# A change to a kernel

A Trainium2 kernel in raw Bass. Each change is traced through the code before it is run; then its result is given, and at the end why.

## The inputs

From the reference program:

~~~python
D_MODEL = 1024
BATCH = 1
SEQ = 512
DEPTH = 2
GRID_W = 64
EPS = 1e-6
Q_BLOCK = 128
ROPE_THETA = 10000.0
NEG_INF = -1e30
N_GROUPS = 4
GROUP_WIDTH = D_MODEL // N_GROUPS
MIX_WIDTH = N_GROUPS * GROUP_WIDTH
D_FF = 256 * ((8 * D_MODEL // 3 + 255) // 256)
NA_HEAD_DIM = 64
NA_HEADS = GROUP_WIDTH // NA_HEAD_DIM
NA_KH = 8
NA_KW = 16
MLA_HEADS = 4
MLA_V = GROUP_WIDTH // MLA_HEADS
MLA_NOPE = 64
MLA_ROPE = 32
MLA_Q_RANK = D_MODEL // 4
MLA_KV_RANK = D_MODEL // 8
DIFF_HEADS = 4
DIFF_V = GROUP_WIDTH // DIFF_HEADS
DIFF_QK = DIFF_V // 2
GQA_HEADS = 4
GQA_KV_HEADS = 2
GQA_DIM = GROUP_WIDTH // GQA_HEADS
T5_BUCKETS = 32
T5_MAX_DIST = 128
A_IN = 3 * NA_HEADS * NA_HEAD_DIM
B_IN = MLA_Q_RANK + MLA_KV_RANK + MLA_ROPE
C_IN = 3 * DIFF_HEADS * DIFF_V
D_IN = (GQA_HEADS + 2 * GQA_KV_HEADS) * GQA_DIM
IN_WIDTH = A_IN + B_IN + C_IN + D_IN
IN_SPLITS = [A_IN, A_IN + B_IN, A_IN + B_IN + C_IN]
DEPTH_2 = 1
D_MIX = D_MODEL
D_GROUP = D_MIX // 4
HEAD_DIM = 64
def setup_inputs(seed=0):
    out = dict(first_inputs(seed))
    for name, value in second_inputs(seed + 1).items():
        if name != "x":
            out[name + "_2"] = value
    return out
def setup_inputs(seed=0):
    import zlib
    import numpy as np
    out = dict(_drawn_inputs(seed))
    spreads = {}
    factors = {'na_q_norm': 2.801,
     'na_k_norm': 3.006,
     'mla_q_lat_norm': 3.06,
     'mla_q_norm': 3.273,
     'mla_k_norm': 2.911,
     'diff_q_norm': 3.804,
     'diff_k_norm': 3.815,
     'gqa_q_norm': 3.039,
     'b_forget_2': 46.28,
     'rwkv_w2_2': 8.0,
     'rwkv_a0_2': 4.501,
     'rwkv_a2_2': 4.441,
     'rwkv_ln_g_2': 5.867,
     'rwkv_ln_b_2': 8.0,
     'lru_conv_b_2': 4.053,
     'lru_b_a_2': 64.0,
     'lru_b_x_2': 50.524}
    for name, (base, spread) in spreads.items():
        noise = np.random.default_rng([zlib.crc32(name.encode()), seed]).standard_normal(out[name].shape)
        drawn = base * np.exp(spread * noise) if base else spread * noise
        out[name] = jnp.asarray(drawn.astype(out[name].dtype))
    for name, factor in factors.items():
        out[name] = (out[name] * factor).astype(out[name].dtype)
    return out
~~~

## The kernel

This version passes the check below. Parts that the changes do not touch are left out, as marked.

~~~python
from contextlib import ExitStack
import numpy as np
import concourse.bass as bass
from concourse import mybir
F32 = mybir.dt.float32
F32R = mybir.dt.float32r
ALU = mybir.AluOpType
ACT = mybir.ActivationFunctionType
AX = mybir.AxisListType
P = 128
D = 1024
S = 512
DEPTH = 2
# ... lines 14 to 16 left out
G = D // 4
F = 256 * ((8 * D // 3 + 255) // 256)
KD = D // P
KF = F // P
# ... lines 21 to 38 left out
PW = 256
PAN = KD * PW
KH = KF // 2
N_HALF = KH + KD
N_FFN = 2 * N_HALF
IN_CHUNKS = [(c, min(PW, IN_W - c)) for c in range(0, IN_W, PW)]
N_PROJ = len(IN_CHUNKS) * T
PAN_IN = N_FFN
PAN_LAT = PAN_IN + len(IN_CHUNKS)
PAN_OUT = PAN_LAT + 1
# ... lines 49 to 55 stand in the diff
                  ("diff_k_norm", 1), ("diff_subln", 1), ("na_beta", 2), ("mla_beta", 2), ("gqa_beta", 2)):
    COLS[_name] = sum(n for _, n in COLS.values()), _n
N_COLS = sum(n for _, n in COLS.values())
ROWS = {}
for _name, _n in (("mla_q_norm", QKD), ("mla_k_norm", QKD), ("gqa_q_norm", HD), ("gqa_k_norm", HD),
                  ("diff_lambda", 4 * DQK), ("lambda_init", 1), ("one_less_init", 1)):
    ROWS[_name] = sum(n for _, n in ROWS.values()), _n
N_ROWS = sum(n for _, n in ROWS.values())
# ... lines 64 to 80 left out
assert PAIRS[0] % 2 == 1
# ... lines 82 to 99 left out
TURNS = ([("na", t, None) for t in range(T)] + [("lat", t, EVERY * t) for t in range(T)] +
# ... lines 101 to 103 left out
TURNS.sort(key=lambda x: -1 if x[2] is None else x[2])
N_TURNED = len(TURNS)
TURN_FREED = {"up": "up", "na": "turn", "lat": "turn", "diff": "turn", "gqa": "turn", "mla": "turn"}
N_TP = sum(TURN_FREED.get(k) == "turn" for k, _, _ in TURNS)
TURNS_BY_STEP = {}
for _n, (_, _, _at) in enumerate(TURNS):
    TURNS_BY_STEP.setdefault(_at, []).append(_n)
assert ML_TURN + EVERY * (2 * T - 1) + 1 <= MIX_END["gqa"] and EVERY * (2 * T - 1) + 1 <= MIX_END["na"]
assert all(len({TURNS[n][0] for n in x}) == 1 for at, x in TURNS_BY_STEP.items() if at is not None)
def nth(step, first, every, n):
    k, rest = divmod(step - first, every)
# ... lines 115 to 117 left out
def turns_freed(n):
    kinds = [TURN_FREED.get(k, "y") for k, _, _ in TURNS[0:n + 1]]
# ... lines 120 to 125 left out
SB_AT = FORGET + HEADS
# ... lines 127 to 132 left out
IN2_PANELS = ([[(a * G, G)] for a in range(4)] + [[(SB_AT + a * G, G)] for a in range(4)] +
              [[(RW_AT + a * G, G)] for a in range(3)] + [[(LORA_AT, 2 * RW_LORA), (FORGET, P - 2 * RW_LORA)]] +
              [[(a, G)] for a in (RG_AT, LX_AT, LG_AT)])
PAN2_OUT = len(IN2_PANELS)
# ... lines 137 to 147 left out
for _name, _n in (("final_g_2", KD), ("rwkv_mu_2", 7), ("rwkv_w0_2", 2), ("rwkv_a0_2", 2),
                  ("rwkv_k_k_2", 2), ("rwkv_k_a_2", 2), ("rwkv_r_k_2", 2), ("lru_conv_w_2", 2 * CONV_W),
                  ("lru_conv_b_2", 2), ("lru_b_a_2", 2), ("lru_b_x_2", 2), ("lru_lambda_2", 2), ("b_forget_2", 1)):
    COLS2[_name] = sum(n for _, n in COLS2.values()), _n
N_COLS2 = sum(n for _, n in COLS2.values())
# ... lines 153 to 171 left out
def at_layer(l, per_layer, n):
    return l * per_layer + n
def build_program(nc, A, out):
    ctx = ExitStack()
    with ctx:
# ... lines 177 to 185 left out
        xT = sb("xT", [P, KD, S])
        h_hi_at = place[0]
        h_hi = sb("h_hi", [P, KD, S], F32R)
        h_lo_at = place[0]
        h_lo = sb("h_lo", [P, KD, S], F32R)
# ... lines 191 to 209 left out
        first_gain = sb("first_gain", [P, KD])
# ... lines 211 to 234 left out
        x_gain = mix_rows[:, 0:2, :]
        sq_sum, rstd = mix_rows[:, 2, :], mix_rows[:, 3, :]
        sq_row, diag = probs, probsT[:, 0, :]
# ... lines 238 to 242 left out
        SCORE, TURNED, MIXED, MISC = 0, 2, 4, 6
        def col(name, j=0, n=1):
            a = COLS[name][0] + j
            return cols[:, a:a + n]
        def mix_gain(mixer, j):
            return col("diff_subln") if mixer == "diff" else col(mixer + "_beta", j)
        def operand(l, c):
            return at_layer(l, 3 * KD, c * KD)
        OPERAND_2 = DEPTH * 3 * KD
# ... lines 252 to 256 left out
        gain_loaded = sem("gain_loaded")
# ... lines 258 to 265 left out
        x_ready = sem("x_ready")
        sq_ready = sem("sq_ready")
# ... lines 268 to 270 left out
        sq_added = sem("sq_added")
        diag_ready = sem("diag_ready")
        spread_done = sem("spread_done")
        gain_ready = sem("gain_ready")
        h_hi_ready = sem("h_hi_ready")
        h_ready = sem("h_ready")
# ... lines 277 to 451 left out
        def hid_at(l, f, half):
            return at_layer(l, 2 * KF, (f - 1) * KF + half * KH)
# ... lines 454 to 457 left out
        def _(sp):
# ... lines 459 to 470 left out
            def load_down(l, f, i, half, d, more=0):
                take(l, i, more)
                w = w_down[f][l].rearrange("(k p) n -> p k n", p=P)
                for a, b in ((0, KH // 2), (KH // 2, KH)):
                    sp.dma_start(raw[:, i % 2, a * P:b * P].rearrange("p (k n) -> p k n", k=b - a),
                                 w[:, half * KH + a:half * KH + b, bass.ds(d * P, P)]).then_inc(raw_loaded[i % 2], 16)
            def load_columns(l, i, w, pieces):
                take(l, i)
                n = sum(m for _, m in pieces)
# ... lines 480 to 487 left out
            def load_ffn(l, f):
                for half in range(2):
                    first = ffn_first(f, half)
                    with sp.Fori(0, KH // 2) as i:
                        for c in range(2):
                            load_gate_up(l, f, first + c, i * 2 + half * KH + c, i)
                    load_gate_up(l, f, first + KH - 1, half * KH + KH - 1)
                    with sp.Fori(0, KD // 2) as i:
                        for c in range(2):
                            load_down(l, f, first + KH + c, half, i * 2 + c, i)
            with sp.Fori(0, DEPTH) as l:
                load_ffn(l, 1)
                for n, piece in enumerate(IN_CHUNKS):
                    load_columns(l, PAN_IN + n, A["w_in"], [piece])
# ... lines 502 to 508 left out
            def load_columns2(n, w, pieces):
                load_columns(DEPTH, n, w, pieces)
            for n, pieces in enumerate(IN2_PANELS):
                if n == 2:
                    sp.wait_ge(x_ready, 4 * DEPTH + 1)
# ... lines 514 to 529 left out
        def _(pool):
            pool.dma_start(first_gain[:, :], A["first_gain"][0]).then_inc(gain_loaded, 16)
            pool.dma_start(cols2[:, :], A["cols2"]).then_inc(cols2_loaded, 16)
            pool.wait_ge(const_loaded, 64)
            def add_squares(n):
                for k in range(1, KD):
                    if k > 1:
                        pool.drain()
                    pool.wait_ge(sq_ready, n * KD + k + 1)
                    pool.tensor_tensor(sq_sum, sq_row[:, 0, :] if k == 1 else sq_sum, sq_row[:, k % 2, :], ALU.add)\
                        .then_inc(sq_added, 1)
            with pool.Fori(0, DEPTH) as l:
                pool.wait_ge(x_ready, at_layer(l, 4, 1))
                pool.dma_start(cols[:, :], A["cols"][l]).then_inc(layer_loaded, 16)
                pool.dma_start(rows[:, :], A["rows"][l].partition_broadcast(P)).then_inc(layer_loaded, 16)
                pool.dma_start(na_bias[:, :, :], A["na_rel"][l]).then_inc(layer_loaded, 16)
                add_squares(at_layer(l, 4, 0))
                pool.wait_ge(layer_loaded, at_layer(l, 48, 48))
                nb = na_bias[:, :, :].rearrange("p h (m c) -> p (h m) c", c=GRID_W)
                pool.tensor_tensor(nb, nb, na_mask[:, :].unsqueeze(1).to_broadcast([P, HEADS * NA_M, GRID_W]),
# ... lines 550 to 559 stand in the diff
            pe.wait_ge(const_loaded, 64)
            for k in range(KD):
                if k >= 4:
                    pe.wait_ge(x_copied, k - 3)
                for t in range(T):
                    last = pe.transpose(bank[k % 4][:, t * P:(t + 1) * P], x_tok[:, t, k * P:(k + 1) * P], ident[:, :])
                last.then_inc(x_turned, 1)
            def root_sums(n, spread_too=True):
                pe.wait_ge(ones_ready, 1)
                pe.wait_ge(sq_added, (n + 1) * (KD - 1))
                for t in range(T):
                    last = pe.matmul(bank[MISC][:, t:t + 1], sq_sum[:, t * P:(t + 1) * P], ones[:, 0:1], start=True, stop=True)
# ... lines 572 to 580 left out
            def product(to, left, right, n, ready=None):
                for k in range(n):
                    if ready is not None:
                        pe.wait_ge(h_ready, ready + k + 1)
# ... lines 585 to 588 left out
            def h_parts(cut=slice(None)):
                return [lambda k, x=x: x[:, k, cut] for x in (h_hi, h_lo)]
            def w_parts(i, k, n, cut, a=0):
                return [lambda k_, x=x: x[:, k_, cut] for x in parts(i, k, n, a)]
            def split(l, i, more=0):
                pe.wait_ge(split_ready[i % 2], used(l, i, more) + 2)
            def gate_up(l, i, b, g, more=0, ready=None):
                split(l, i, more)
# ... lines 597 to 601 left out
            def down(l, i, b, d, hid_count, more=0):
                split(l, i, more)
                pe.wait_ge(hid_ready, hid_count)
                pe.wait_ge(down_added, d + 1)
                product(bank[MIXED + b][:, :], w_parts(i, KH, P, slice(None)),
                        [lambda k, x=x: x[:, k, :] for x in (hid_hi, hid_lo)], KH).then_inc(down_done, 1)
            def ffn(l, f):
                c = 0 if f == 1 else 2
                n_norm = at_layer(l, 4, c)
                for half in range(2):
                    first, g = ffn_first(f, half), hid_at(l, f, half)
                    if half == 0:
                        gate_up(l, first, 0, g, ready=operand(l, c))
                        root_sums(n_norm)
                    with pe.Fori(0, KH // 2) as i:
                        for c in range(2):
                            j = c + 1 - half
                            gate_up(l, first + j, j % 2, g + i * 2 + j, i)
                    if half == 1:
                        gate_up(l, first + KH - 1, 0, g + KH - 1)
                    d = down_at(l, f, half)
                    with pe.Fori(0, KD // 2) as i:
                        for c in range(2):
                            down(l, first + KH + c, c, d + i * 2 + c, g + KH, i)
            def project(l):
                for n, (a, w) in enumerate(IN_CHUNKS):
                    i = PAN_IN + n
# ... lines 629 to 631 left out
                    split(l, i)
                    for t in range(T):
# ... lines 634 to 636 left out
                        product(bank[m % 4][:, 0:w], h_parts(slice(t * P, (t + 1) * P)), w_parts(i, KD, w, slice(None)), KD,
                                operand(l, 1) if m == 0 else None).then_inc(proj_done, 1)
                    if n == 0:
                        root_sums(at_layer(l, 4, 1), False)
            def turn(l, n):
                kind, t, _ = TURNS[n]
# ... lines 643 to 655 left out
                elif kind == "mla":
# ... lines 657 to 766 left out
            def turn_tokens(n, parts):
                if n >= 2:
                    if 4 <= n - 2 < 12:
                        pe.wait_ge(turn2_copied, n - 2 - 4 + 1)
                    else:
                        pe.wait_ge(y_split, at_layer(DEPTH, 2 * len(MIXERS), n - 2 + 1))
# ... lines 773 to 1000 left out
            project_out(DEPTH, PAN2_OUT, at_layer(DEPTH, 2 * len(MIXERS), 6), out2_done, out2_added, 0)
            root_sums(4 * DEPTH + 1)
            pe.wait_ge(x_ready, 4 * DEPTH + 3)
            for t in range(T):
                for half in range(2):
# ... lines 1006 to 1008 left out
                    for j in range(4):
                        last = pe.transpose(bank[m % 4][:, j * P:(j + 1) * P], xT[:, half * 4 + j, t * P:(t + 1) * P],
                                            ident[:, :])
                    last.then_inc(y_turned, 1)
        @block.scalar
        def _(act):
            def split(l, i, n, more=0):
# ... lines 1016 to 1022 stand in the diff
                        act.copy(h_hi[:, k, :], x_gain[:, k % 2, :]).then_inc(h_hi_ready, 1)
                    if k >= 2:
                        act.wait_ge(sq_added, n * (KD - 1) + max(k - 2, 1))
                    act.activation(sq_row[:, k % 2, :], xT[:, k, :], ACT.Square).then_inc(sq_ready, 1)
# ... lines 1027 to 1030 left out
            def norm_root(n):
                act.preload_act_table_set("natural_log_exp_and_others")
                act.wait_ge(mean_ready, n + 1)
                inverse_root(rstd_tok[:, :], mean_sq[:, :]).then_inc(rstd_ready, 1)
            def gate_up(l, g, b, at):
                act.wait_ge(gate_scaled, g + 1)
                act.activation(silu[:, b, :], silu[:, b, :], ACT.Silu).then_inc(silu_ready, 1)
            def hid_part(g, b, at):
# ... lines 1039 to 1045 stand in the diff
                    first, g = ffn_first(f, half), hid_at(l, f, half)
                    if half == 0:
                        norm_root(n_norm)
                    def tile(j, i, next_):
                        at = bass.ds(i * (2 * S) + j * S, S) if i is not None else slice(j * S, (j + 1) * S)
                        turn_ = 0 if i is None else i * 2
                        more = 0 if i is None else i
                        gate_up(l, g + turn_ + j, j % 2, at)
                        split(l, first + j + 2, next_, more)
                        hid_part(g + turn_ + j, j % 2, at)
                    tile(0, None, PAN)
                    with act.Fori(0, (KH - 3) // 2) as i:
                        for j in (1, 2):
                            tile(j, i, PAN)
                    for j in (KH - 2, KH - 1):
                        tile(j, None, KH * P)
                    d = down_at(l, f, half)
                    with act.Fori(0, KD // 2 - 1) as i:
                        for c in range(2):
                            act.wait_ge(down_done, d + i * 2 + c + 1)
                            split(l, first + KH + c + 2, KH * P, i)
                    for c in range(2):
# ... lines 1068 to 1075 stand in the diff
                for n, (a, w) in enumerate(IN_CHUNKS):
                    for t in range(T):
                        m = n * T + t
                        act.wait_ge(proj_done, at_layer(l, N_PROJ, m + 1))
                        act.activation(proj[:, t, a:a + w], bank[m % 4][:, 0:w], ACT.Copy, scale=rstd_tok[:, t:t + 1])\
                            .then_inc(proj_copied, 1)
                    if n + 2 < len(IN_CHUNKS):
                        split(l, PAN_IN + n + 2, KD * IN_CHUNKS[n + 2][1])
# ... lines 1084 to 1091 left out
            def out_splits(l, first, done, count, after):
                for c in range(D // PW + 2):
                    if c >= 2:
                        act.wait_ge(done, count + (c - 1) * (PW // P))
                    if c < D // PW:
                        split(l, first + c, PAN)
                    elif after is not None:
                        split(l, after + c - D // PW, PAN)
            def squares(l, g):
                order = list(GROUPS).index(g)
                a, n = GROUPS[g][0][0], sum(x[2] * x[3] for x in GROUPS[g])
# ... lines 1103 to 1111 left out
            def turn_copy(l, n):
                kind, t, _ = TURNS[n]
                act.wait_ge(turned, at_layer(l, N_TURNED, n + 1))
                whole = bank[MISC + n % 2]
                if kind == "up":
                    a, w = ((MQ_AT, HEADS * QKD), (KV_AT, HEADS * P))[t % 2]
                    act.copy(proj[:, t // 2, a:a + w], whole[:, 0:w]).then_inc(up_copied, 1)
                    return
                b = whole[:, :].rearrange("p (j s) -> p j s", j=4)
                cut = slice(t * P, (t + 1) * P)
                if kind == "lat":
                    for j in range(2):
                        act.activation(lat_T[:, j, cut], b[:, j, :], ACT.Copy, scale=col("mla_q_lat_norm", j))
                    last = act.activation(lat_T[:, 2, cut], b[:, 2, :], ACT.Copy, scale=col("mla_kv_lat_norm"))
                elif kind == "gqa":
                    last = act.copy(qk_T[:, GQ_T:GQ_T + 3, cut], b[:, 0:3, :])
                elif kind == "mla":
                    o = ML_T + HEADS * (t % 2)
                    last = act.copy(qk_T[0:QKD, o:o + HEADS, t // 2 * P:(t // 2 + 1) * P], b[0:QKD])
                else:
                    o = NA_T if kind == "na" else DF_T
                    act.activation(qk_T[:, o:o + 2, cut], b[:, 0:2, :], ACT.Copy, scale=col(kind + "_q_norm"))
                    last = act.activation(qk_T[:, o + 2:o + 4, cut], b[:, 2:4, :], ACT.Copy, scale=col(kind + "_k_norm"))
                last.then_inc(turn_copied, 1)
            def attention(l):
                act.wait_ge(lam_dots, at_layer(l, 1, 1))
                act.activation(lam[:, 0:2], lam[:, 0:2], ACT.Exp).then_inc(lam_exps, 1)
                for step in range(N_U + GN_COPY + 1):
                    for n, mixer in enumerate(MIXERS):
                        if step == MIX_END[mixer] + GN_COPY:
                            for j in range(2):
                                m = turn_at("y " + mixer, j)
                                act.wait_ge(turned, at_layer(l, N_TURNED, m + 1))
                                act.activation(h_hi[:, 2 * MIX_AT[mixer] + j, :], bank[MISC + m % 2][:, :], ACT.Copy,
# ... lines 1146 to 1166 left out
                    if step == ML_ROOT:
                        act.wait_ge(lat_mean, at_layer(l, 1, 1))
                        inverse_root(lat_rs[:, :, :], lat_ms[:, :, :]).then_inc(lat_root, 1)
                    for n, mixer in enumerate(MIXERS):
# ... lines 1171 to 1181 stand in the diff
                attention(l)
# ... lines 1183 to 1189 stand in the diff
                return KD * sum(w for _, w in IN2_PANELS[n])
            def project2():
                norm_root(4 * DEPTH)
                act.drain()
                for m, (n, kind, at, t) in enumerate(IN2_STEPS):
# ... lines 1195 to 1198 left out
                    if (m + 1 == N_IN2 or IN2_STEPS[m + 1][0] != n) and n + 2 < len(IN2_PANELS):
                        split(DEPTH, n + 2, in2_width(n + 2))
# ... lines 1201 to 1243 left out
            def lru_first_parts():
                for ct in range(2):
                    act.wait_ge(lru_done, ct + 1)
                    act.copy(h_hi[:, 6 + ct, :], lru_a[:, ct, :]).then_inc(lru_hi, 1)
# ... lines 1248 to 1320 left out
            def mixed_copies(m, k):
                for j in range(2):
                    act.wait_ge(turn2, m + j + 1)
                    act.copy(h_hi[:, k + j, :], bank[MISC + (m + j) % 2][:, :]).then_inc(y_hi_ready, 1)
            def rwkv():
# ... lines 1326 to 1333 left out
                for c in range(T):
# ... lines 1335 to 1339 left out
                            act.wait_ge(level_u[par], c * LEVELS + v + 1)
                            act.copy(level_U[:, o], bank[LEVEL_U[par]][:, o]).then_inc(level_u_ready[par], 1)
                    act.wait_ge(wu_done, c + 1)
                    act.copy(w_T, bank[4][:, 0:G])
# ... lines 1344 to 1351 stand in the diff
            silu_gates()
            act.preload_act_table_set("natural_log_exp_and_others")
            forget_logs()
            fox()
# ... lines 1356 to 1362 left out
            out_splits(DEPTH, PAN2_OUT, out2_done, 0, None)
            norm_in(4 * DEPTH + 1)
            norm_root(4 * DEPTH + 1)
        @block.vector
        def _(dve):
# ... lines 1368 to 1372 left out
            for k in range(KD):
                dve.wait_ge(x_turned, k + 1)
                last = dve.tensor_copy(xT[:, k, :], bank[k % 4][:, :])
                last.then_inc(x_copied, 1)
            dve.drain()
            dve.nop().then_inc(x_ready, 1)
            def split(l, i, n, more=0):
# ... lines 1380 to 1398 stand in the diff
                dve.wait_ge(rstd_ready, n + 1)
                for t in range(T):
                    last = dve.tensor_scalar(diag[:, t * P:(t + 1) * P], ident[:, :], rstd_tok[:, t:t + 1], None, ALU.mult)
                last.then_inc(diag_ready, 1)
                if spread_too:
                    dve.wait_ge(spread_done, n + 1)
# ... lines 1405 to 1415 stand in the diff
            def hidden(l, g, b, at, next_):
                dve.wait_ge(gate_up_done, g + 1)
                dve.tensor_tensor(silu[:, b, :], bank[2 * b][:, :], rstd, ALU.mult).then_inc(gate_scaled, 1)
                dve.wait_ge(silu_ready, g + 1)
                dve.tensor_tensor(hid_full[:, b, :], silu[:, b, :], bank[2 * b + 1][:, :], ALU.mult).then_inc(pair_free, 1)
                dve.drain()
                dve.tensor_tensor(hid_full[:, b, :], hid_full[:, b, :], rstd, ALU.mult).then_inc(hid_whole, 1)
                next_()
# ... lines 1424 to 1433 stand in the diff
                        norm_root(n_norm)
                    def tile(j, i, next_):
                        at = bass.ds(i * (2 * S) + j * S, S) if i is not None else slice(j * S, (j + 1) * S)
                        turn_ = 0 if i is None else i * 2
                        more = 0 if i is None else i
                        hidden(l, g + turn_ + j, j % 2, at, lambda: split(l, first + j + 2, next_, more))
                    tile(0, None, PAN)
                    with dve.Fori(0, (KH - 3) // 2) as i:
                        for j in (1, 2):
                            tile(j, i, PAN)
                    for j in (KH - 2, KH - 1):
                        tile(j, None, KH * P)
                    d = down_at(l, f, half)
                    def add(c, i):
                        turn_ = KD - 2 if i is None else i * 2
                        dve.wait_ge(down_done, d + turn_ + c + 1)
                        x = x_flat[:, bass.ds(i * (2 * S) + c * S, S)] if i is not None else xT[:, KD - 2 + c, :]
                        dve.scalar_tensor_tensor(x, bank[MIXED + c][:, :], 0.5, x, ALU.mult, ALU.add).then_inc(down_added, 1)
                    with dve.Fori(0, KD // 2 - 1) as i:
                        for c in range(2):
                            add(c, i)
                            split(l, first + KH + c + 2, KH * P, i)
                    for c in range(2):
# ... lines 1457 to 1464 stand in the diff
                return dve.tensor_scalar(ms, ms, 1.0 / width, EPS, ALU.mult, ALU.add)
            def spread(v, n):
                return v.unsqueeze(2).to_broadcast([P, v.shape[1], n])
            def across(v, n):
                return v.unsqueeze(1).to_broadcast([P, n, v.shape[1]])
            def rotate(x, heads, cos, sin, half, parts):
# ... lines 1471 to 1483 left out
                for r in range(parts):
# ... lines 1485 to 1487 left out
                    if parts == 1:
                        last = dve.tensor_tensor(v[:, :, r], t0, t1, ALU.add)
# ... lines 1490 to 1492 left out
                    for g in range(2):
                        dve.tensor_tensor(x[:, g:4:2, r * w:(r + 1) * w], f0[:, 2 * g:2 * g + 2], f1[:, 2 * g:2 * g + 2],
                                          ALU.add)
                    last = dve.tensor_tensor(x[:, 4:6, r * w:(r + 1) * w], f0[:, 4:6], f1[:, 4:6], ALU.add)
                return last
            ROPE_AT = {"mla": (0, ROPE), "gqa": (2 * ROPE, 2 * ROPE + HD)}
            def seg_sums(l, g, ts=range(T)):
                order = list(GROUPS).index(g)
                for t in ts:
                    dve.wait_ge(seg_sq, at_layer(l, len(GROUPS) * T, order * T + t + 1))
                    for a, s0, n, w in GROUPS[g]:
                        o = a - GROUPS[g][0][0]
                        last = dve.tensor_reduce(seg_ms[:, t, s0:s0 + n], squares_row(g, t)[:, o:o + n * w]
                                                 .rearrange("p (n w) -> p n w", n=n), AX.X, ALU.add)
# ... lines 1507 to 1525 left out
            def project(l):
                for n in range(len(IN_CHUNKS)):
                    if n + 2 < len(IN_CHUNKS):
                        split(l, PAN_IN + n + 2, KD * IN_CHUNKS[n + 2][1])
# ... lines 1530 to 1541 left out
                dve.tensor_reduce(lam[:, 0:2], junk[:, 0:2 * DQK].rearrange("p (a d) -> p a d", a=2), AX.X, ALU.add)\
                    .then_inc(lam_dots, 1)
                dve.tensor_scalar(col("diff_subln"), col("diff_subln"), row("one_less_init"), None, ALU.mult)
# ... lines 1545 to 1564 left out
            def mla_scale(l, t, j):
                if t == 0 and j == 0:
                    dve.wait_ge(lat_root, at_layer(l, 1, 1))
                x, gain = mla_heads(t)[j], ("mla_q_norm", "mla_k_norm")[j]
# ... lines 1569 to 1605 left out
            def pair(l, u):
                first = (u - 1) % 4
                dve.wait_ge(probs_ready, at_layer(l, N_U, u + 1))
                dve.reciprocal(share[:, first:first + 2], total[:, first:first + 2])
                dve.drain()
                dve.tensor_scalar(ratio[:, :], share[:, first + 1:first + 2], total[:, first:first + 1], lam[:, 3:4],
# ... lines 1612 to 1614 left out
                dve.scalar_tensor_tensor(p, p, ratio[:, :], probs[:, (u - 1) % 2, :], ALU.mult, ALU.add)\
                    .then_inc(pair_ready, 1)
            def attention(l):
                dve.wait_ge(bias_ready, at_layer(l, 1, 1))
                dve.wait_ge(lam_exps, at_layer(l, 1, 1))
                dve.tensor_tensor(lam[:, 2:3], lam[:, 1:2], lam[:, 0:1], ALU.subtract)
                dve.drain()
                dve.tensor_tensor(lam[:, 3:4], lam[:, 2:3], row("lambda_init"), ALU.subtract)
                dve.drain()
                for step in range(N_U + GN_COPY + 1):
                    for n, mixer in enumerate(MIXERS):
                        if step == MIX_END[mixer] + GN_COPY:
                            for j in range(2):
                                dve.wait_ge(y_hi_ready, at_layer(l, 2 * len(MIXERS), 2 * n + j + 1))
                                k = 2 * MIX_AT[mixer] + j
                                dve.scalar_tensor_tensor(h_lo[:, k, :], bank[MISC + turn_at("y " + mixer, j) % 2][:, :],
                                                         mix_gain(mixer, j), h_hi[:, k, :].bitcast(F32),
                                                         ALU.mult, ALU.subtract).then_inc(y_split, 1)
# ... lines 1633 to 1635 left out
                    if u < N_U:
# ... lines 1637 to 1640 left out
                        if b is not None:
                            dve.scalar_tensor_tensor(s, s, qk_scale(mixer), b, ALU.mult, ALU.add)
# ... lines 1643 to 1660 left out
                    for n, mixer in enumerate(MIXERS):
# ... lines 1662 to 1664 left out
                        if 0 <= i < T:
# ... lines 1666 to 1669 left out
                            dve.tensor_reduce(gn_ms[:, i, 0:parts], junk[:, :].rearrange("p (n w) -> p n w", n=parts),
                                              AX.X, ALU.add)
# ... lines 1672 to 1686 left out
            def project_out(l, first, done, added, count, after):
                for c in range(2):
                    split(l, first + c, PAN)
                for c in range(D // PW):
                    for j in range(PW // P):
                        d = c * (PW // P) + j
                        dve.wait_ge(done, count + d + 1)
                        dve.tensor_tensor(xT[:, d, :], xT[:, d, :], bank[d % 4][:, :], ALU.add).then_inc(added, 1)
                    if c + 2 < D // PW:
                        split(l, first + c + 2, PAN)
                    elif after is not None:
# ... lines 1698 to 1716 stand in the diff
                    if kind != "tok":
                        dve.wait_ge(in2_done, m + 1)
                    if kind == "feat":
                        scale = HD ** -0.5 if at in (FQ_T, SQ_T) else 1.0
                        last = dve.scalar_tensor_tensor(feat2[:, at + t, :], b[:, :], scale, rstd, ALU.mult, ALU.mult)
                    elif kind == "rw":
                        last = dve.tensor_tensor(rw_raw[:, at + t, :], b[:, :], rstd, ALU.mult)
                    elif kind == "lora":
                        n_ = 2 * RW_LORA
                        dve.tensor_tensor(rw_raw[0:n_, at, :], b[0:n_, :], rstd[0:n_, :], ALU.mult)
                        last = dve.tensor_tensor(forget, b[n_:n_ + HEADS, :], rstd[n_:n_ + HEADS, :], ALU.mult)
                    if kind != "tok":
                        last.then_inc(in2_feat, 1)
                    if (m + 1 == N_IN2 or IN2_STEPS[m + 1][0] != n) and n + 2 < len(IN2_PANELS):
                        split(DEPTH, n + 2, KD * sum(w for _, w in IN2_PANELS[n + 2]))
            def mixed_parts(m, k):
                for j in range(2):
                    dve.wait_ge(y_hi_ready, at_layer(DEPTH, 2 * len(MIXERS), m + j + 1))
                    dve.tensor_tensor(h_lo[:, k + j, :], bank[MISC + j][:, :], h_hi[:, k + j, :].bitcast(F32), ALU.subtract)\
                        .then_inc(y_split, 1)
            def forget_cum_sums():
# ... lines 1738 to 1741 left out
                dve.tensor_scalar(forget, forget, col2("b_forget_2", rows_=HEADS), None, ALU.add).then_inc(forget_in, 1)
                dve.wait_ge(forget_ln, 1)
                dve.scalar_tensor_tensor(forget, forget, 0.0, forget_abs, ALU.min, ALU.subtract)
                dve.drain()
                dve.tensor_tensor_scan(forget_cum, ones_wide[0:HEADS], forget, 0.0, ALU.mult, ALU.add)
# ... lines 1747 to 1751 left out
            def lru_conv_of(ct):
                x, xc = feat2[:, LX_T + ct, :], lru_xc[:, ct, :]
                dve.tensor_scalar(xc, x, col2("lru_conv_w_2", (CONV_W - 1) * 2 + ct), col2("lru_conv_b_2", ct),
                                  ALU.mult, ALU.add)
                for back in range(1, CONV_W):
                    dve.drain()
                    dve.scalar_tensor_tensor(xc[:, back:], x[:, :S - back], col2("lru_conv_w_2", (CONV_W - 1 - back) * 2 + ct),
                                             xc[:, back:], ALU.mult, ALU.add)
# ... lines 1760 to 1763 left out
            def lru_log_a():
# ... lines 1765 to 1767 left out
                dve.tensor_tensor(lru_sp[:, 0:2], lru_sp[:, 0:2], lru_sp[:, 2:4], ALU.add)
# ... lines 1769 to 1776 left out
            def lru_input_room():
                dve.wait_ge(lru_exps, 1)
                for ct in range(2):
                    dve.scalar_tensor_tensor(lru_t[:, ct, :], lru_e[:, ct, :], 1.0, lru_t[:, ct, :], ALU.add, ALU.mult)
# ... lines 1781 to 1784 left out
            def lru_scan():
# ... lines 1786 to 1789 left out
                for ct in range(2):
                    dve.tensor_tensor_scan(lru_e[:, ct, :], lru_a[:, ct, :], lru_i[:, ct, :], 0.0, ALU.mult, ALU.add)
# ... lines 1792 to 1795 left out
            def lru_second_parts():
                for ct in range(2):
                    dve.wait_ge(lru_hi, ct + 1)
                    dve.tensor_tensor(h_lo[:, 6 + ct, :], lru_a[:, ct, :], h_hi[:, 6 + ct, :].bitcast(F32), ALU.subtract)
                dve.drain()
            def rwkv_shift(j):
                n = P if j < 6 else 2 * RW_LORA
                x, m = rw_raw[0:n, j, :], rw_mix[0:n, j, :]
                dve.tensor_tensor(m[:, 1:], x[:, :S - 1], x[:, 1:], ALU.subtract)
                dve.tensor_scalar(m[:, 0:1], x[:, 0:1], -1.0, None, ALU.mult)
                dve.drain()
                dve.scalar_tensor_tensor(m, m, col2("rwkv_mu_2", j, rows_=n), x, ALU.mult, ALU.add)
# ... lines 1808 to 1893 left out
            def stick():
                for step in range(N_FOX + 3):
                    u = step
                    if u < N_FOX:
# ... lines 1898 to 1913 left out
                        dve.tensor_tensor(rest[:, cut], rest[:, cut], small("strict_add"), ALU.add).then_inc(sb_logit, 1)
# ... lines 1915 to 1919 left out
            def rwkv_chunks():
# ... lines 1921 to 1923 left out
                for c in range(T):
# ... lines 1925 to 1933 left out
                    def less(to, par, one, x):
                        z = slice(par * 2 * P, (par + 1) * 2 * P)
                        view = lambda y: y[:, z].rearrange("p (z t) -> p z t", z=2)
                        dve.tensor_tensor(view(to), across(ident[:, :], 2) if one else view(to), view(x), ALU.subtract)
# ... lines 1938 to 1965 left out
                    for half in range(2):
# ... lines 1967 to 1970 left out
                        for par in range(2):
                            o = slice(par * P, (par + 1) * P)
                            last = dve.scalar_tensor_tensor(sa_tok[rows_, o], bank[6 + par][rows_, 0:P], -1.0, u_tok[rows_, o],
                                                            ALU.mult, ALU.subtract)
                        last.then_inc(sa_ready, 1)
                        dve.wait_ge(state_done, g + 1)
                        dve.tensor_tensor(s_tmp[:, 0:P], states[:, g % 3, :], bank[0][:, 0:P], ALU.add)
# ... lines 1978 to 1987 left out
            def rwkv_out():
# ... lines 1989 to 1993 left out
                dve.tensor_reduce(ms, y, AX.X, ALU.add)
# ... lines 1995 to 1997 left out
                dve.tensor_tensor(y, y, spread(ms, HD), ALU.subtract)
# ... lines 1999 to 2001 left out
                dve.tensor_reduce(ms, sq, AX.X, ALU.add)
                dve.drain()
                dve.tensor_scalar(ms, ms, 1.0 / HD, GN_EPS, ALU.mult, ALU.add).then_inc(yn_mean, 1)
# ... lines 2005 to 2007 left out
                dve.drain()
                dve.tensor_tensor(y_tok, y_tok, across(small("ln_g"), T), ALU.mult)
                dve.drain()
                dve.tensor_tensor(y_tok, y_tok, across(small("ln_b"), T), ALU.add)
# ... lines 2012 to 2021 stand in the diff
            fox()
            gate(mixed[:, 0], TOK_FG, 0)
            mixed_parts(0, 0)
            stick()
# ... lines 2026 to 2031 left out
            project_out(DEPTH, PAN2_OUT, out2_done, out2_added, 0, None)
            norm_out(4 * DEPTH + 1, "final_g_2", col2)
# ... lines 2034 to 2075 left out
def lay_out(inputs):
# ... lines 2077 to 2080 left out
    def columns(v, n):
        v = np.tile(v, (1, max(1, P * n // v.shape[1])))
        return v.reshape(DEPTH, n, P).transpose(0, 2, 1)
    arrays["cols"] = np.ascontiguousarray(np.concatenate([columns(a[k], n) for k, (_, n) in COLS.items()], 2))
    arrays["first_gain"] = np.ascontiguousarray(np.concatenate([a["ffn1_norm"], a["norm_g_2"]], 0)
                                                .reshape(DEPTH + 1, KD, P).transpose(0, 2, 1))
    init = np.array([[0.8 - 0.6 * np.exp(-0.3 * l)] for l in range(DEPTH)])
    given = {"lambda_init": init.astype(np.float32), "one_less_init": (1.0 - init).astype(np.float32),
             "diff_lambda": a["diff_lambda"].reshape(DEPTH, -1)}
    arrays["rows"] = np.ascontiguousarray(np.concatenate([given.get(k, a.get(k)) for k in ROWS], 1))
    rpb = a["na_rpb"]
    rel = np.zeros((DEPTH, 2, GRID_W, HEADS, NA_M, GRID_W), np.float32)
# ... lines 2093 to 2097 left out
    arrays["na_rel"] = rel.reshape(DEPTH, P, HEADS, NA_M * GRID_W)
# ... lines 2099 to 2104 left out
    arrays["cols2"] = np.ascontiguousarray(np.concatenate([columns2(k, n) for k, (_, n) in COLS2.items()], 1))
# ... lines 2106 to 2121 left out
~~~

## The check

Each version is built for the chip and then run in the instruction-level simulator with its race detector on. The run must end, and the outputs must be finite and agree with the reference within bounds. A version can fail by a data race, a semaphore race, a deadlock, NaN or inf, wrong values, a read of memory that it has not written, or a refusal by the build. The simulator fills memory that was never written with NaN and refuses most reads of bytes that still belong to an earlier tile.

## Change 1, to the kernel above

~~~diff
--- before.py
+++ after.py
@@ -49,7 +49,7 @@
 PAN_FFN2 = PAN_OUT + D // PW
 N_PAN = PAN_FFN2 + N_FFN
 PER_SLOT = ((N_PAN + 1) // 2, N_PAN // 2)
-assert KH % 2 and KD % 2 == 0
+assert KH % 2 and KD % 2 == 0 and N_PAN % 2
 COLS = {}
 for _name, _n in (("mix_norm", KD), ("ffn2_norm", KD), ("final_norm", KD), ("na_q_norm", 1),
                   ("na_k_norm", 1), ("mla_q_lat_norm", 2), ("mla_kv_lat_norm", 1), ("diff_q_norm", 1),
@@ -550,10 +550,8 @@
                                    ALU.add).then_inc(bias_ready, 1)
                 add_squares(at_layer(l, 4, 1))
                 pool.dma_start(first_gain[:, :], A["first_gain"][l + 1]).then_inc(gain_loaded, 16)
-                for c in (2, 3):
-                    add_squares(at_layer(l, 4, c))
-            for c in range(2):
-                add_squares(4 * DEPTH + c)
+                add_squares(at_layer(l, 4, 2))
+            add_squares(4 * DEPTH)
         @block.tensor
         def _(pe):
             pe.wait_ge(x_loaded, 16)
@@ -1016,7 +1014,8 @@
                 act.wait_ge(raw_loaded[i % 2], (used(l, i, more) + 1) * 32)
                 act.copy(w_hi[:, i % 2, 0:n], raw[:, i % 2, 0:n]).then_inc(hi_ready[i % 2], 1)
             def norm_in(n, first=None):
-                act.wait_ge(x_ready, n + 1)
+                if first is None:
+                    act.wait_ge(x_ready, n + 1)
                 for k in range(KD):
                     if first is not None:
                         act.wait_ge(gain_ready, first + k + 1)
@@ -1039,7 +1038,7 @@
                 act.wait_ge(hid_whole, g + 1)
                 act.copy(hid_hi_flat[:, at], hid_full[:, b, :]).then_inc(hid_hi_ready, 1)
             hid_hi_flat = hid_hi[:, :, :].rearrange("p k s -> p (k s)")
-            def ffn(l, f, after):
+            def ffn(l, f):
                 c = 0 if f == 1 else 2
                 n_norm = at_layer(l, 4, c)
                 for half in range(2):
@@ -1068,8 +1067,10 @@
                         act.wait_ge(down_done, d + KD - 2 + c + 1)
                         if half == 0:
                             split(l, ffn_first(f, 1) + c, PAN)
-                        elif after is not None:
-                            split(l, after + c, PAN)
+                        elif f == 1:
+                            split(l, PAN_IN + c, PAN)
+                        else:
+                            split(l + 1, 1 - c, PAN)
             def project(l):
                 norm_root(at_layer(l, 4, 1))
                 act.drain()
@@ -1171,11 +1172,11 @@
                         if step == MIX_END[mixer] + GN_ROOT:
                             act.wait_ge(gn_mean, at_layer(l, len(MIXERS), n + 1))
                             inverse_root(gn_rs[:, :, :], gn_ms[:, :, :]).then_inc(gn_root, 1)
+            for c in range(2):
+                split(0, c, PAN)
             with act.Fori(0, DEPTH) as l:
-                for c in range(2):
-                    split(l, c, PAN)
                 norm_in(at_layer(l, 4, 0), operand(l, 0))
-                ffn(l, 1, PAN_IN)
+                ffn(l, 1)
                 act.wait_ge(layer_loaded, at_layer(l, 48, 48))
                 norm_in(at_layer(l, 4, 1), operand(l, 1))
                 project(l)
@@ -1183,7 +1184,7 @@
                 act.wait_ge(mix_done, at_layer(l, N_OUT, N_OUT))
                 out_splits(l, PAN_OUT, out_done, at_layer(l, KD, 0), PAN_FFN2)
                 norm_in(at_layer(l, 4, 2), operand(l, 2))
-                ffn(l, 2, None)
+                ffn(l, 2)
                 norm_in(at_layer(l, 4, 3))
                 norm_root(at_layer(l, 4, 3))
             def in2_width(n):
@@ -1344,8 +1345,6 @@
                     act.copy(u_tok, bank[5][:, 0:G]).then_inc(wu_ready, 1)
                 act.wait_ge(yn_mean, 1)
                 inverse_root(gn_rs[:, :, :], gn_ms[:, :, :]).then_inc(yn_root, 1)
-            for c in range(2):
-                split(DEPTH, c, in2_width(c))
             norm_in(4 * DEPTH, OPERAND_2)
             act.wait_ge(cols2_loaded, 16)
             project2()
@@ -1380,19 +1379,28 @@
                 dve.wait_ge(hi_ready[i % 2], used(l, i, more) + 1)
                 dve.tensor_tensor(w_lo[:, i % 2, 0:n], raw[:, i % 2, 0:n], w_hi[:, i % 2, 0:n].bitcast(F32), ALU.subtract)\
                     .then_inc(split_ready[i % 2], 1)
+            def gained(first, k, gain):
+                if k >= 2:
+                    dve.wait_ge(h_ready, first + k - 1)
+                dve.tensor_scalar(x_gain[:, k % 2, :], xT[:, k, :], col(gain, k) if gain else first_gain[:, k:k + 1], None,
+                                  ALU.mult).then_inc(gain_ready, 1)
+            def gained_low(first, k):
+                dve.wait_ge(h_hi_ready, first + k + 1)
+                dve.tensor_tensor(h_lo[:, k, :], x_gain[:, k % 2, :], h_hi[:, k, :].bitcast(F32), ALU.subtract)\
+                    .then_inc(h_ready, 1)
             def norm_in(first, gain=None):
-                def whole(k):
-                    if k >= 2:
-                        dve.wait_ge(h_ready, first + k - 1)
-                    dve.tensor_scalar(x_gain[:, k % 2, :], xT[:, k, :], col(gain, k) if gain else first_gain[:, k:k + 1], None, ALU.mult)\
-                        .then_inc(gain_ready, 1)
-                whole(0)
+                gained(first, 0, gain)
                 for k in range(KD):
                     if k + 1 < KD:
-                        whole(k + 1)
-                    dve.wait_ge(h_hi_ready, first + k + 1)
-                    dve.tensor_tensor(h_lo[:, k, :], x_gain[:, k % 2, :], h_hi[:, k, :].bitcast(F32), ALU.subtract)\
-                        .then_inc(h_ready, 1)
+                        gained(first, k + 1, gain)
+                    gained_low(first, k)
+            def add_squares(n):
+                for k in range(1, KD):
+                    if k > 1:
+                        dve.drain()
+                    dve.wait_ge(sq_ready, n * KD + k + 1)
+                    dve.tensor_tensor(sq_sum, sq_row[:, 0, :] if k == 1 else sq_sum, sq_row[:, k % 2, :], ALU.add)\
+                        .then_inc(sq_added, 1)
             def norm_root(n, spread_too=True):
                 dve.wait_ge(ssq_ready, n + 1)
                 dve.tensor_scalar(mean_sq[:, :], bank[MISC][:, 0:T], 1.0 / D, EPS, ALU.mult, ALU.add).then_inc(mean_ready, 1)
@@ -1405,11 +1413,28 @@
                     dve.tensor_copy(rstd, bank[MISC + 1][:, :])
                     dve.drain()
             def norm_out(n, gain, column=col):
+                add_squares(n)
                 norm_root(n)
                 for k in range(KD):
                     last = dve.scalar_tensor_tensor(xT[:, k, :], xT[:, k, :], column(gain, k), rstd, ALU.mult, ALU.mult)
                 last.then_inc(x_ready, 1)
                 dve.drain()
+            def norm_out_and_in(l):
+                n, first = at_layer(l, 4, 3), operand(l + 1, 0)
+                add_squares(n)
+                norm_root(n)
+                dve.wait_ge(gain_loaded, at_layer(l + 1, 16, 16))
+                for k in range(KD + 2):
+                    if k < KD:
+                        last = dve.scalar_tensor_tensor(xT[:, k, :], xT[:, k, :], col("final_norm", k), rstd,
+                                                        ALU.mult, ALU.mult)
+                    if k == KD - 1:
+                        last.then_inc(x_ready, 1)
+                    if 1 <= k <= KD:
+                        dve.drain()
+                        gained(first, k - 1, None)
+                    if k >= 2:
+                        gained_low(first, k - 2)
             x_flat = xT[:, :, :].rearrange("p k s -> p (k s)")
             hid_hi_flat = hid_hi[:, :, :].rearrange("p k s -> p (k s)")
             hid_lo_flat = hid_lo[:, :, :].rearrange("p k s -> p (k s)")
@@ -1424,10 +1449,9 @@
                 dve.wait_ge(hid_hi_ready, g + 1)
                 dve.tensor_tensor(hid_lo_flat[:, at], hid_full[:, b, :], hid_hi_flat[:, at].bitcast(F32), ALU.subtract)\
                     .then_inc(hid_ready, 1)
-            def ffn(l, f, after):
+            def ffn(l, f):
                 c = 0 if f == 1 else 2
                 n_norm = at_layer(l, 4, c)
-                norm_in(operand(l, c), "ffn2_norm" if f == 2 else None)
                 for half in range(2):
                     first, g = ffn_first(f, half), hid_at(l, f, half)
                     if half == 0:
@@ -1457,8 +1481,10 @@
                         add(c, None)
                         if half == 0:
                             split(l, ffn_first(f, 1) + c, PAN)
-                        elif after is not None:
-                            split(l, after + c, PAN)
+                        elif f == 1:
+                            split(l, PAN_IN + c, PAN)
+                        else:
+                            split(l + 1, 1 - c, PAN)
                 dve.drain()
                 dve.nop().then_inc(x_ready, 1)
             def mean_square(ms, width):
@@ -1698,19 +1724,21 @@
                         split(l, after + c + 2 - D // PW, PAN)
                 dve.drain()
                 dve.nop().then_inc(x_ready, 1)
+            for c in range(2):
+                split(0, c, PAN)
+            dve.wait_ge(gain_loaded, 16)
+            norm_in(0)
             with dve.Fori(0, DEPTH) as l:
-                for c in range(2):
-                    split(l, c, PAN)
-                dve.wait_ge(gain_loaded, at_layer(l, 16, 16))
-                ffn(l, 1, PAN_IN)
+                ffn(l, 1)
                 dve.wait_ge(layer_loaded, at_layer(l, 48, 48))
                 norm_in(operand(l, 1), "mix_norm")
                 norm_root(at_layer(l, 4, 1), False)
                 project(l)
                 attention(l)
                 project_out(l, PAN_OUT, out_done, out_added, at_layer(l, KD, 0), PAN_FFN2)
-                ffn(l, 2, None)
-                norm_out(at_layer(l, 4, 3), "final_norm")
+                norm_in(operand(l, 2), "ffn2_norm")
+                ffn(l, 2)
+                norm_out_and_in(l)
             def project2():
                 for m, (n, kind, at, t) in enumerate(IN2_STEPS):
                     b = bank[m % 4]
@@ -2012,10 +2040,6 @@
                 dve.drain()
                 dve.tensor_tensor(y_tok, y_tok, y_sq, ALU.add)
             dve.wait_ge(cols2_loaded, 16)
-            dve.wait_ge(gain_loaded, 16 * (DEPTH + 1))
-            for c in range(2):
-                split(DEPTH, c, KD * sum(w for _, w in IN2_PANELS[c]))
-            norm_in(OPERAND_2)
             norm_root(4 * DEPTH)
             project2()
             forget_cum_sums()
~~~

### Trace

1. The hunks, in order.
- The assert gains `N_PAN % 2`.
- Pool drops `add_squares` for norms 4l+3 and 4*DEPTH+1.
- ACT `norm_in` waits on `x_ready` only if `first is None`.
- ACT `ffn` loses `after`. The end of its second half splits `PAN_IN + c`, or `(l + 1, 1 - c)` when f is 2.
- The ACT splits of panels 0 and 1 move ahead of the layer loop, and the `DEPTH` splits go away.
- DVE factors out `gained` and `gained_low` (`x_gain`, `h_lo`, `gain_ready`, `h_ready`) and gets its own `add_squares` (`sq_sum`, `sq_added`).
- `norm_out` calls it, and a new `norm_out_and_in` fuses the final norm of layer l with the operand of layer l+1.
- The DVE `ffn` and main loop are changed to match. The standalone `norm_in(OPERAND_2)` and the wait `gain_loaded, 16 * (DEPTH + 1)` go.

2. Constants. F = 2816, so KF = 22, KH = 11, N_HALF = 19 and N_FFN = 38. IN_W is 768+416+768+512 = 2464 if it equals the reference width, which gives 10 chunks. Then PAN_IN = 38, PAN_LAT = 48, PAN_OUT = 49, PAN_FFN2 = 53 and N_PAN = 91. That is odd, so the assert holds.

3. Is `split(l + 1, 1 - c, PAN)` aimed at the right slot? The last down panels of ffn2 are 89 (slot 1) and 90 (slot 0). After c = 0, panel 89 is consumed and panel 1 of the next layer takes slot 1. After c = 1, panel 90 is consumed and panel 0 takes slot 0. SP loads panel 0 first into raw slot 0, whose panel 90 was split already, so the reversed split order starves nobody. At l = DEPTH-1 the splits serve panels 0 and 1 of the second part, each of width KD * G = 2048 = PAN. The bodies of `used` and `take` are left out; the printed slots agree.

4. `sq_added` now has two incrementing engines. Can a wait be met by the wrong one? Pool ends norm 4l+2 at (4l+3)*7. PE waits for that in `root_sums`, DVE continues from the root, and only later does DVE add for 4l+3. In the other direction, the last DVE increment reaches PE, then `ssq_ready`, DVE, `gain_ready`, ACT, `sq_ready` and Pool. The increments are chained, and `sq_sum` is handed over along the same chain.

5. DVE `add_squares` has a drain between dependent adds. ACT overwrites row 0 at k = 2 only after one add, and at k = 4 only after two. The operands are fp32 SBUF rows, legal for VectorE. It is placed before DVE `norm_root`, while ACT `norm_in(4l+3)` waits `x_ready` 4l+4, given at the end of ffn2. That part advances.

6. Removed ACT wait on `x_ready`: does ACT read unfinished `xT`? In the layer, `dve.drain()` follows the adds before `gained`, whose increment ACT waits for. In the fused loop, stt(k-1) is followed by `dve.drain()` and then `gained(first, k - 1, None)`. The Trainium skill says a same-engine read after write needs more than program order; the drain is there. `xT` is safe.

7. `x_gain` reuse: at iteration k, `gained(k-1)` waits `h_ready` first+k-2, supplied by `gained_low(k-3)` in iteration k-1. The counts match, and that `gained_low` had waited until ACT finished reading the slot.

8. `first_gain`: the wait is 16(l+2), and Pool has issued l+2 loads once `add_squares(4l+1)` is past. At l = DEPTH-1 this is 16(DEPTH+1), which replaces the deleted wait. The operand index `operand(DEPTH, 0)` equals `OPERAND_2`.

9. `x_ready` values: 1 at start, 2 after ffn1, 3 after `project_out`, 4 after ffn2, 5 from stt(7) in the fused loop of l = 0. Who needs 5? Pool, at the top of layer 1: `pool.wait_ge(x_ready, at_layer(l, 4, 1))` = 5, and this stands before `add_squares(at_layer(l, 4, 0))`, norm 4. Can DVE reach k = 7 while Pool still waits there?

10. Run it for l = 0, first = operand(1,0) = 24. `sq_added` stands at 28 after DVE's norm 3.
- k = 0: stt(0).
- k = 1: stt(1), drain, `gained(0)`. ACT copies `h_hi` 0 and squares 0 without a wait.
- k = 2: stt(2), `gained(1)`, `gained_low(0)`. ACT copies 1 and squares 1.
- k = 3: stt(3), `gained(2)`, `gained_low(1)`. ACT copies 2, so `h_hi_ready` = 27, then at k = 2 executes `act.wait_ge(sq_added, n * (KD - 1) + max(k - 2, 1))` = 28+1 = 29.
- k = 4: stt(4), `gained(3)`, `gained_low(2)` waits 27 and passes.
- k = 5: stt(5), `gained(4)`, `gained_low(3)` waits `h_hi_ready` 28.

11. Does anything supply 29 or 28? The 29th `sq_added` is the first add of norm 4. DVE adds only norms 3, 7 and 9, so it belongs to Pool, which is held at `x_ready` 5. `h_hi_ready` 28 needs the ACT copy of k = 3, behind the square of k = 2 in ACT's program order. `x_ready` 5 needs stt(7), two DVE iterations beyond the blocked `gained_low(3)`. The cycle is DVE → ACT → Pool → DVE. The printed ACT body has copy, wait and square adjacent, so no hidden line breaks it.

12. Did the old form have this cycle? `norm_out` finished all eight products and incremented `x_ready` before any `gained`, so Pool was released first. The initial `norm_in(0)` is also fine, since `x_ready` is 1 by then. At l = DEPTH-1 Pool has left the loop and `add_squares(4 * DEPTH)` has no `x_ready` wait, so only the step from layer 0 to layer 1 blocks.

13. Weighing: slots, gains, shared `sq_added` and the `xT` hazards close by steps 3 to 8. The circular wait of step 11 depends on no timing and is met at the end of layer 0, before any output. The forecast is that the run stops with DVE, ACT and Pool waiting on each other.

Verdict before the run: it deadlocks (chance of passing: 3 in 100).

### Result

The version deadlocked.

~~~text
DeadlockException: Deadlock detected!
simulate(): machine quiescent with 14 timeline(s) still parked — deadlock:
  Core 0: ACT waits for PL, PL waits for DVE, DVE waits for ACT.
  The program has branches, so an instruction said to be still to come may never run.
  Core 0: ACT is stuck at I-7421 (Activation, kernel.py:1025): sq_added (Sem119) is 28 and must be >= 29. PL I-804 (TensorTensor, kernel.py:539) adds 1 on each pass of its loop, and PL is stuck in that loop at I-13740; 41 more instructions would add to it.
  Core 0: PL is stuck at I-13740 (FusedRegOps, just before kernel.py:543): x_ready (Sem114) is 4 and must be >= 5. DVE I-10377 (Drain, just before kernel.py:1385) adds 1 on each pass of its loop, and DVE is stuck in that loop at I-12469; 5 more instructions would add to it.
  Core 0: DVE is stuck
~~~

## Trying a fix

Step 11 found this cycle: ACT lacks `sq_added` 29, Pool lacks `x_ready` 5, and DVE, whose line the message cuts, waits at `gained_low`. Pool must add norm 4 before that wait, which must still precede the `cols` load because the last product reads `final_norm`.

~~~diff
--- before.py
+++ after.py
@@ -540,9 +540,9 @@
                         .then_inc(sq_added, 1)
             with pool.Fori(0, DEPTH) as l:
+                add_squares(at_layer(l, 4, 0))
                 pool.wait_ge(x_ready, at_layer(l, 4, 1))
                 pool.dma_start(cols[:, :], A["cols"][l]).then_inc(layer_loaded, 16)
                 pool.dma_start(rows[:, :], A["rows"][l].partition_broadcast(P)).then_inc(layer_loaded, 16)
                 pool.dma_start(na_bias[:, :, :], A["na_rel"][l]).then_inc(layer_loaded, 16)
-                add_squares(at_layer(l, 4, 0))
                 pool.wait_ge(layer_loaded, at_layer(l, 48, 48))
                 nb = na_bias[:, :, :].rearrange("p h (m c) -> p (h m) c", c=GRID_W)
~~~

Pool's first add needs only `sq_ready` 34, which the squares of k = 0 and 1 give, so `sq_added` 29 arrives and DVE goes on to `x_ready` 5. The loads of `cols`, `rows` and `na_bias` still follow that wait, and their readers wait on `layer_loaded`. `sq_sum` passes from DVE to Pool through PE, DVE and ACT. The remaining risk is a reuse of memory in left-out lines during the fused norm, which the deadlock hid; a pass is likely. Chance of passing: 88 in 100.

The patched version passed the check.

The run confirms that moving Pool's adds of norm 4l ahead of its `x_ready` wait cures the fault. It adds no wait; it gives up issuing the loads of `cols`, `rows` and `na_bias` before those adds. The memory reuse that the forecast feared in left-out lines raised no error. The patched version was not run on a chip.

## Why change 1 failed

The deciding rule comes from the code: each engine meets its waits in program order, so Pool's adds of norm 4 cannot pass the `x_ready` wait that stands before them. Before the change, `norm_out` finished all eight products and raised `x_ready` before any `gained`, and this protected Pool's order. A chip would hang too (not run). The Trainium skill's page on debugging hangs names unsatisfiable semaphore waits as a usual cause.

The trace in hindsight. Steps 10 and 11 decided it, and they hold. The result also settles that the build accepted the program and that the first pass of the layer loop ran as far as the fused loop in `norm_out_and_in`; the slot order of step 3 did not stop it. Step 3 rested partly on the left-out bodies of `used` and `take`, and step 2 on an input width taken from the reference. The pass of the patched version supports steps 3 to 8, on the slots, the shared `sq_added`, `xT`, `x_gain` and `first_gain`, as far as the simulator checks them.

To carry over. When a change interleaves a producer loop with its consumer, list every engine that the consumer needs in mid-loop, and check that none of them first waits for a signal that the producer raises only after the point where it waits for the consumer.
